# A change to a kernel

A Trainium2 kernel in Tile for eight cores. Each change is traced through the code before it is run; then its result is given, and at the end why.

## The inputs

From the reference program:

~~~python
D_MODEL = 2048
BATCH = 1
SEQ = 256
DEPTH = 1
EPS = 1e-6
CHUNK = 128
A_GROUPS = 8
A_WIDTH = 1024
A_GROUP_DIM = A_WIDTH // A_GROUPS
B_WIDTH = 1024
SHORT_CONV = 3
ATTN_HEADS = 8
ATTN_HEAD_DIM = 128
C_WIDTH = ATTN_HEADS * ATTN_HEAD_DIM
IDX_HEADS = 16
IDX_HEAD_DIM = 64
TOPK_MAX = 256
Q_BLOCK = 128
NUM_BUCKETS = 32
MAX_DISTANCE = 128
NEG_INF = -1e30
SECTION_SIZES = (
    A_WIDTH, A_WIDTH, A_WIDTH,
    B_WIDTH, B_WIDTH, B_WIDTH, B_WIDTH,
    C_WIDTH, C_WIDTH, C_WIDTH, C_WIDTH,
    IDX_HEADS * IDX_HEAD_DIM, IDX_HEAD_DIM, IDX_HEADS,
    D_MODEL, D_MODEL, D_MODEL,
)
IN_COLS = 18512
kernel_name = "hybrid_gated_sgu_shortconv_dsa"
_drawn_inputs = setup_float32
def setup_float32(seed: int = 0) -> dict:
    key = jax.random.key(0)
    ks = jax.random.split(key, 14)
    f32 = jnp.float32
    nrm = lambda k, shape, s: jax.random.normal(k, shape, f32) * s
    return {
        "x": nrm(ks[0], (BATCH, SEQ, D_MODEL), 1.0),
        "norm_g": 1.0 + nrm(ks[1], (DEPTH, D_MODEL), 0.02),
        "w_in": nrm(ks[2], (DEPTH, D_MODEL, IN_COLS), D_MODEL ** -0.5),
        "a_ws": nrm(ks[3], (DEPTH, A_GROUPS, CHUNK, CHUNK), CHUNK ** -0.5),
        "a_b": 1.0 + nrm(ks[4], (DEPTH, A_GROUPS, CHUNK), 0.1),
        "b_conv": nrm(ks[5], (DEPTH, SHORT_CONV, B_WIDTH), SHORT_CONV ** -0.5),
        "p_a": nrm(ks[6], (DEPTH, A_WIDTH, D_MODEL), A_WIDTH ** -0.5),
        "p_b": nrm(ks[7], (DEPTH, B_WIDTH, D_MODEL), B_WIDTH ** -0.5),
        "p_c": nrm(ks[8], (DEPTH, C_WIDTH, D_MODEL), C_WIDTH ** -0.5),
        "w_o": nrm(ks[9], (DEPTH, D_MODEL, D_MODEL), D_MODEL ** -0.5),
        "rel_bias": nrm(ks[10], (NUM_BUCKETS, ATTN_HEADS), 0.5),
        "final_g": 1.0 + nrm(ks[11], (D_MODEL,), 0.02),
    }
def setup_float32(seed=0):
    import zlib
    import numpy as np
    out = dict(_drawn_inputs(seed))
    spreads = {}
    factors = {'norm_g': 3.01, 'final_g': 8.444, 'a_b': 5.079, 'rel_bias': 4.338}
    for name, (base, spread) in spreads.items():
        noise = np.random.default_rng([zlib.crc32(name.encode()), seed]).standard_normal(out[name].shape)
        drawn = base * np.exp(spread * noise) if base else spread * noise
        out[name] = __import__('jax').numpy.asarray(drawn.astype(out[name].dtype))
    for name, factor in factors.items():
        out[name] = (out[name] * factor).astype(out[name].dtype)
    return out
def setup_inputs():
    return {k: jnp.asarray(v).astype(jnp.bfloat16) for k, v in setup_float32(0).items()}
~~~

## The kernel

This version passes the check below.

~~~python
import math
import ml_dtypes
import numpy as np
from concourse import bass, mybir
from concourse.libnrt import PhysicalAddress, get_dma_mask_from_physical, logical_to_physical_core_id
ALL = ("core_a", "core_b", "hbm")
BF = mybir.dt.bfloat16
F32 = mybir.dt.float32
ACT = mybir.ActivationFunctionType
ALU = mybir.AluOpType
AX = mybir.AxisListType
NEG = -1e30
GONE = -3e38
EVEN = (11264, 8192, 1024, 0, 2048, 6144)
ODD = (7168, 10240, 9216, 5120, 4096, 3072)
AHEAD = 9
EARLY = 20
LATE = 42
GATES = (12368, 14416, 16464)
def input_shard_spec():
    return {
        "a_ws": (None, ALL, None, None),
        "a_b": (None, ALL, None),
        "b_conv": (None, None, ALL),
        "p_a": (None, None, ALL),
        "p_b": (None, None, ALL),
        "p_c": (None, None, ALL),
        "w_o": (None, None, ALL),
        "rel_bias": (None, ALL),
        "final_g": (ALL,),
    }
def bf(a):
    return np.ascontiguousarray(np.asarray(a, dtype=np.float32).astype(ml_dtypes.bfloat16))
def bias_runs():
    n = 255 - np.arange(256)
    nf = np.maximum(n, 1).astype(np.float32)
    large = 16 + (np.log(nf / np.float32(16)) / np.float32(math.log(8.0)) * np.float32(16)).astype(np.int32)
    bucket = np.where(n < 16, n, np.minimum(large, 31))
    edges = [0] + [i for i in range(1, 256) if bucket[i] != bucket[i - 1]] + [256]
    return [(lo, hi, int(bucket[lo])) for lo, hi in zip(edges, edges[1:]) if bucket[lo] >= 16]
def consts():
    causal = np.where(np.arange(256)[None, :] <= np.arange(256)[:, None], 0.0, NEG)
    return bf(causal)
def send_pair(tc, cc, recv, src, dst):
    for arm in tc.SwitchCoreId([mybir.EngineType.Pool], n=128):
        base = arm.logical - arm.logical % 8
        me = arm.logical % 8
        phys = tuple(logical_to_physical_core_id(base + r, arm.node_id_4, trn_type="TRN2") for r in range(8))
        par = me & 1
        pa = PhysicalAddress.from_phys(phys[me ^ 1])
        m = get_dma_mask_from_physical(arm.pa.phys, phys[me ^ 1])
        cc.remote_dma_fused([bass.RemoteDMATransfer(dma_engine_mask=m, srcs=[src[:, 1 - par]], dsts=[bass.Dst(dst[:, par], rid=pa.rid, pnc=pa.pnc, write_sem=recv.sem)])])
    cc.wait_inc(recv, 16, acquire=[dst[:]])
class Stream:
    def __init__(self, nc, early, pool, sources, late):
        self.late = late
        self.early = early
        self.nc, self.pool, self.sources, self.tiles = nc, pool, sources, []
    def load(self, last):
        while len(self.tiles) <= min(last, len(self.sources) - 1):
            if len(self.tiles) < LATE:
                pool, name = (self.early, "e") if len(self.tiles) < EARLY else (self.pool, "w")
                t = pool.tile([128, 4, 256], BF, name=name)
            else:
                t = self.late.tile([128, 8, 256], BF, name=f"late{len(self.tiles) - LATE}")
            self.nc.sync.dma_start(out=t[:], in_=self.sources[len(self.tiles)])
            self.tiles.append(t)
    def get(self, i):
        self.load(i + (AHEAD if i >= EARLY else AHEAD - 3))
        return self.tiles[i]
def send_first(tc, cc, messages):
    for arm in tc.SwitchCoreId([mybir.EngineType.Pool], n=128):
        base = arm.logical - arm.logical % 8
        me = arm.logical % 8
        first = logical_to_physical_core_id(base, arm.node_id_4, trn_type="TRN2")
        pa = PhysicalAddress.from_phys(first)
        m = get_dma_mask_from_physical(arm.pa.phys, first)
        for recv, src, dst in messages:
            cc.remote_dma_fused([bass.RemoteDMATransfer(dma_engine_mask=m, srcs=[src], dsts=[bass.Dst(dst[:, me, 0:src.shape[1]], rid=pa.rid, pnc=pa.pnc, write_sem=recv.sem)])])
        if me == 0:
            for recv, src, dst in messages:
                cc.wait_inc(recv, 96, acquire=[dst[:]])
def kernel(tc, ins, outs):
    nc = tc.nc
    x, out = ins["x"][0], outs[0][0]
    w_in = ins["w_in"][0].rearrange("(k p) c -> p k c", p=128)
    causal_np = consts()
    causal_d = nc.inline_tensor(causal_np, name="causal_d")
    scratch = nc.dram_tensor("bias_rows", [23, 512], BF)
    with tc.sbuf_pool(name="sb", bufs=1) as sb, tc.sbuf_pool(name="we", bufs=7) as we, tc.sbuf_pool(name="wp", bufs=10) as wp, tc.sbuf_pool(name="lp", bufs=1) as lp, \
            tc.psum_pool(name="acc", bufs=3) as acc, tc.psum_pool(name="trp", bufs=2) as trp, tc.psum_pool(name="att", bufs=3) as att:
        def T(shape, dt, name):
            return sb.tile(shape, dt, name=name)
        rik = T([64, 8, 32], BF, "rik")
        rq = T([128, 8, 2, 32], BF, "rq")
        r1 = T([128, 2, 3, 256], BF, "r1")
        r2 = T([128, 2, 2, 256], BF, "r2")
        r3 = T([128, 2, 1, 256], BF, "r3")
        rk = T([80, 8, 32], F32, "rk")
        rmask = T([32, 8, 256], BF, "rmask")
        yall = [T([128, 8, 256], BF, f"yall{i}") for i in range(3)]
        mall = [T([128, 8, 128], BF, f"mall{i}") for i in range(4)]
        fin = [T([128, 8, 132], F32, f"fin{i}") for i in range(2)]
        fsq = T([128, 8, 3], F32, "fsq")
        g1 = T([128, 2, 3, 256], BF, "g1")
        g2 = T([128, 2, 2, 256], BF, "g2")
        g3 = T([128, 2, 1, 256], BF, "g3")
        wi_own = T([128, 2, 80], BF, "wi_own")
        xn = T([128, 4, 2, 512], BF, "xn")
        def load_x(eng, b):
            eng.dma_start(out=xn[:, b], in_=x[:, 512 * b:512 * b + 512].rearrange("(h p) c -> p h c", p=128))
        ident_t = T([128, 128], BF, "ident")
        ident = ident_t[:]
        rows = T([16, 128], BF, "rows")
        tapb = T([128, 3], BF, "tapb")
        load_x(nc.sync, 0)
        load_x(nc.scalar, 1)
        nc.scalar.dma_start(out=rows[:], in_=ins["norm_g"][0].rearrange("(k p) -> k p", p=128))
        nc.gpsimd.memset(ident, 0.0)
        nc.gpsimd.affine_select(out=ident, in_=ident, pattern=[[-1, 128]], compare_op=ALU.not_equal, fill=1.0, base=0, channel_multiplier=1)
        zeros = T([128, 512], BF, "zeros")
        nc.vector.memset(zeros[:], 0.0)
        frow = T([23, 512], BF, "frow")
        nc.vector.memset(frow[:, 256:512], NEG)
        warm = T([128, 8], F32, "warm")
        nc.vector.memset(warm[:], 0.0)
        nc.scalar.activation(out=warm[:, 0:1], in_=warm[:, 1:2], func=ACT.Tanh)
        pid = nc.sync.partition_id()
        par = pid % 2
        def pair_cols(j):
            return EVEN[j] + 128 * pid + par * (ODD[j] - EVEN[j] - 128)
        pieces = []
        for col in [pair_cols(j) for j in range(6)] + [g + 256 * pid for g in GATES]:
            pieces += [w_in[:, 4 * b:4 * b + 4, bass.ds(col, 256)] for b in range(4)]
        pieces[0:8] = [pieces[4 * n + b] for b in range(4) for n in range(2)]
        for name in ("p_a", "p_c", "p_b"):
            v = ins[name][0].rearrange("(r p) c -> p r c", p=128)
            pieces += [v[:, 4 * b:4 * b + 4, :] for b in range(2)]
        v = ins["w_o"][0].rearrange("(r p) c -> p r c", p=128)
        pieces += [v[:, 8 * b:8 * b + 8, :] for b in range(2)]
        st_ = Stream(nc, we, wp, pieces, lp)
        st_.load(1)
        load_x(nc.sync, 2)
        st_.load(3)
        load_x(nc.sync, 3)
        st_.load(4)
        rb = T([23, 32], BF, "rb")
        nc.sync.dma_start(out=rb[:], in_=ins["rel_bias"].rearrange("b o -> o b").to_broadcast([23, 32]))
        st_.load(5)
        nc.sync.dma_start(out=wi_own[:], in_=w_in[:, bass.ds(2 * pid, 2), 12288:12368])
        st_.load(6)
        fold = T([128, 128], BF, "fold")
        nc.vector.memset(fold[:], 0.0)
        with nc.allow_low_precision(reason="each sum has one term that is not zero"):
            nc.vector.tensor_reduce(out=fold[:, 0:32], in_=ident.rearrange("p (g j) -> p j g", g=4), axis=AX.X, op=ALU.add)
        for i in range(2):
            nc.vector.memset(fin[i][:], 0.0)
        nc.vector.memset(fin[0][:, 0, 130:131], 1e-6)
        nc.vector.memset(fsq[:], 0.0)
        nc.vector.memset(fsq[:, 0, 2:3], 1e-6)
        causal = T([32, 256], BF, "causal")
        ws = T([128, 128], BF, "ws")
        ab = T([128, 128], BF, "ab")
        with tc.manual_schedule(), tc.collective(replica_groups=[list(range(8))], shared_outs=[t[:] for t in (rik, rq, r1, r2, r3, rk, rmask, *yall, *mall, *fin, fsq)], sems=15) as cc:
            s = cc.sems
            def gather(dst, src, sem):
                cc.remote_dma_broadcast_einops(dst, src, remote_sem=sem, repeat="R p f -> S p R f")
                cc.wait_inc(sem, 16, acquire=[dst])
            ppid = nc.gpsimd.partition_id()
            idle = att.tile([128, 512], F32, name="at")
            for i in range(5):
                nc.tensor.matmul(idle[:], lhsT=zeros[:, 0:128], rhs=zeros[:], start=True, stop=True)
            mhalf = T([128, 2], F32, "mhalf")
            nc.gpsimd.memset(mhalf[:], -0.5)
            iwT = T([96, 32], F32, "iwT")
            iq = T([128, 2, 2, 4, 32], BF, "iq")
            for t in (iwT, iq):
                nc.gpsimd.memset(t[:], 0.0)
            xT = T([128, 16, 256], BF, "xT")
            ss = T([128, 2, 4], F32, "ss")
            junk = T([128, 512], BF, "junk")
            junk2 = T([128, 512], BF, "junk2")
            ps0, ps1 = [acc.tile([128, 2, 256], F32, name="ps") for _ in range(2)]
            def transposes(b):
                pool, name = ((trp, "tp"), (att, "at"))[b % 2]
                tiles = [pool.tile([128, 4, 256], BF, name=name) for _ in range(2)]
                for kk in range(4):
                    for h in range(2):
                        nc.tensor.transpose(tiles[kk % 2][:, kk // 2, 128 * h:128 * h + 128], xn[:, b, h, 128 * kk:128 * kk + 128], ident)
                return tiles
            def scaled(b, tiles):
                for kk in range(4):
                    k = 4 * b + kk
                    if kk % 2:
                        nc.scalar.activation(out=xT[:, k, :], in_=tiles[1][:, kk // 2, :], func=ACT.Copy, scale=gcol[:, k:k + 1])
                    else:
                        nc.vector.tensor_scalar(out=xT[:, k, :], in0=tiles[0][:, kk // 2, :], scalar1=gcol[:, k:k + 1], scalar2=None, op0=ALU.mult)
            def squares(b):
                nc.scalar.activation(out=junk[:], in_=xn[:, b, 0, :], func=ACT.Square, accum_out=ss[:, 0, b:b + 1])
                nc.vector.scalar_tensor_tensor(out=junk2[:], in0=xn[:, b, 1, :], scalar=1.0, in1=xn[:, b, 1, :], op0=ALU.mult, op1=ALU.mult, accum_out=ss[:, 1, b:b + 1])
            def part(ps, base, b, lo=0, hi=4):
                w = st_.get(base + b)
                for kk in range(lo, hi):
                    k = 4 * b + kk
                    for h in range(2):
                        nc.tensor.matmul(ps[:, h, :], lhsT=w[:, kk, 128 * h:128 * h + 128], rhs=xT[:, k, :], start=k == 0 and h == 0, stop=k == 15 and h == 1)
            t0 = transposes(0)
            gp = att.tile([128, 4, 256], BF, name="at")
            nc.tensor.transpose(gp[:, 0, 0:16], rows[0:16, :], ident[0:16, 0:16])
            gcol = T([128, 16], F32, "gcol")
            nc.vector.tensor_copy(out=gcol[:], in_=gp[:, 0, 0:16])
            scaled(0, t0)
            scaled(1, transposes(1))
            squares(0)
            squares(1)
            def both(b):
                part(ps0, b, b)
                part(ps1, b + 1, b)
            both(0)
            scaled(2, transposes(2))
            squares(2)
            both(1)
            squares(3)
            scaled(3, transposes(3))
            both(2)
            part(ps0, 3, 3, 0, 2)
            s2 = T([128, 2], F32, "s2")
            nc.vector.tensor_reduce(out=s2[:], in_=ss[:], axis=AX.X, op=ALU.add)
            nc.vector.tensor_scalar(out=s2[:], in0=s2[:], scalar1=1.0 / 2048, scalar2=1e-6, op0=ALU.mult, op1=ALU.add)
            rstd = T([128, 2], F32, "rstd")
            nc.gpsimd.tensor_tensor(out=rstd[:], in0=s2[:], in1=mhalf[:], op=ALU.pow)
            xk = T([128, 2, 256], BF, "xk")
            nc.gpsimd.tensor_copy(out=xk[:], in_=xT[:, bass.ds(ppid * 2, 2), :])
            xown = T([128, 2, 256], BF, "xown")
            nc.gpsimd.tensor_copy(out=xown[:], in_=xn[:, bass.ds(ppid // 2, 1), :, bass.ds((ppid % 2) * 256, 256)].rearrange("p o h c -> p (o h) c"))
            nc.sync.dma_start(out=causal[:], in_=causal_d[bass.ds(pid * 32, 32), :])
            nc.sync.dma_start(out=ws[:], in_=ins["a_ws"][0, 0])
            rep = T([128, 2, 32], F32, "rep")
            nc.vector.tensor_copy(out=rep[:], in_=rstd[:].unsqueeze(2).to_broadcast([128, 2, 32]))
            rept = T([128, 2, 32], F32, "rept")
            nc.vector.transpose(out=rept[:].rearrange("p h q -> p (h q)"), in_=rep[:].rearrange("p h q -> p (h q)"))
            rbc = T([128, 256], F32, "rbc")
            for a in range(4):
                row = rbc[0:32].rearrange("p (h a q) -> p h a q", h=2, a=4)[:, :, a, :]
                if a < 2:
                    nc.vector.tensor_copy(out=row, in_=rept[32 * a:32 * a + 32])
                else:
                    nc.scalar.activation(out=row, in_=rept[32 * a:32 * a + 32], func=ACT.Copy)
            nc.vector.tensor_copy(out=rbc[32:64], in_=rbc[0:32])
            nc.scalar.activation(out=rbc[64:96], in_=rbc[0:32], func=ACT.Copy)
            nc.vector.tensor_copy(out=rbc[96:128], in_=rbc[0:32])
            rbc2 = rbc[:].unsqueeze(1).to_broadcast([128, 2, 256])
            def evac(dst, ps):
                nc.vector.tensor_tensor(out=dst, in0=ps, in1=rbc2, op=ALU.mult)
            nc.sync.dma_start(out=tapb[:], in_=ins["b_conv"][0].rearrange("t c -> c t"))
            kp = att.tile([128, 512], F32, name="at")
            for k in range(2):
                nc.tensor.matmul(kp[0:80, 0:256], lhsT=wi_own[:, k, :], rhs=xk[:, k, :], start=k == 0, stop=k == 1)
            kpart = T([80, 256], F32, "kpart")
            nc.scalar.activation(out=kpart[:], in_=kp[0:80, 0:256], func=ACT.Copy)
            cc.remote_dma_broadcast_einops(rk[:], kpart[:], remote_sem=s[13], rearrange="R p (S q) -> S p R q")
            cc.wait_inc(s[13], 16, acquire=[rk[:]])
            part(ps0, 3, 3, 2, 4)
            evac(g1[:, :, 0, :], ps0[:])
            cc.remote_dma_broadcast_einops(rq[:], g1[:, :, 0, :], remote_sem=s[1], rearrange="R p h (S q) -> S p R h q")
            cc.wait_inc(s[1], 16, acquire=[rq[:]])
            part(ps1, 4, 3)
            evac(g1[:, :, 1, :], ps1[:])
            def section(base):
                ps = acc.tile([128, 2, 256], F32, name="ps")
                for b in range(4):
                    part(ps, base, b)
                return ps
            ps2 = acc.tile([128, 2, 256], F32, name="ps")
            def part2(b):
                w = st_.get(8 + b)
                for kk in range(4):
                    k = 4 * b + kk
                    for t in range(2):
                        nc.tensor.matmul(ps2[:, t, :], lhsT=xT[:, k, 128 * t:128 * t + 128], rhs=w[:, kk, :], start=k == 0 and t == 0, stop=k == 15 and t == 1)
            part2(0)
            part2(1)
            iko = T([64, 32], BF, "iko")
            with nc.allow_low_precision(reason="the sums of eight float32 terms are rounded once"):
                nc.vector.tensor_reduce(out=iko[:], in_=rk[0:64].rearrange("p r q -> p q r"), axis=AX.X, op=ALU.add)
                nc.vector.tensor_reduce(out=iwT[64:80, :], in_=rk[64:80].rearrange("p r q -> p q r"), axis=AX.X, op=ALU.add)
            gather(rik[:], iko[:], s[0])
            for lo, hi, bucket in bias_runs():
                nc.gpsimd.tensor_copy(out=frow[:, lo:hi], in_=rb[:, bucket:bucket + 1].to_broadcast([23, hi - lo]))
            nc.gpsimd.tensor_copy(out=frow[:, 240:256], in_=rb[:, 15::-1])
            wsm = T([128, 128], BF, "wsm")
            nc.gpsimd.affine_select(out=wsm[:], in_=ws[:], pattern=[[-1, 128]], compare_op=ALU.is_ge, fill=0.0, base=0, channel_multiplier=1)
            part2(2)
            iwt = T([32, 32], F32, "iwt")
            nc.vector.transpose(out=iwt[:], in_=iwT[64:96, :])
            hw = T([128, 4], F32, "hw")
            for a in range(4):
                nc.vector.tensor_copy(out=hw[32 * a:32 * a + 32, :], in_=iwt[:, 4 * a:4 * a + 4])
            part2(3)
            for t in range(2):
                nc.scalar.activation(out=g1[:, :, 2, 128 * t:128 * t + 128], in_=ps2[:, t, :].rearrange("p (h c) -> p h c", h=2), func=ACT.Copy, scale=rstd[:, t:t + 1])
            send_pair(tc, cc, s[2], g1, r1)
            nc.gpsimd.tensor_copy(out=r1[:, bass.ds(ppid % 2, 1)], in_=g1[:, bass.ds(ppid % 2, 1)])
            bias = T([128, 256], BF, "bias")
            masked = [T([128, 128], BF, "masked0"), T([128, 256], BF, "masked1")]
            ikT = T([128, 256], BF, "ikT")
            for t in range(2):
                nc.vector.tensor_tensor(out=ikT[64 * t:64 * t + 64, :], in0=rik[:].rearrange("p r f -> p (r f)"), in1=rbc[0:64, :], op=ALU.mult)
            for t in range(2):
                half = slice(64 * t, 64 * t + 64)
                nc.vector.tensor_copy(out=iq[half, t], in_=rq[half, 0:8:2].rearrange("p r h q -> p h r q"))
            relu = T([128, 4, 256], BF, "relu")
            ps3 = acc.tile([128, 2, 256], F32, name="ps")
            part(ps3, 12, 0)
            part(ps3, 12, 1, 0, 2)
            for t in range(2):
                rs = att.tile([128, 512], F32, name="at")
                for h in range(2):
                    nc.tensor.matmul(rs[:, 256 * h:256 * h + 256], lhsT=iq[:, t, h].rearrange("p r q -> p (r q)"), rhs=ikT[:], start=True, stop=True)
                nc.scalar.activation(out=relu[:, t::2, :], in_=rs[:].rearrange("p (a b) -> p a b", a=2), func=ACT.Relu)
            heads = [T([128, 256], F32, f"heads{g}") for g in range(3)] + [T([128, 256], BF, "heads3")]
            for n, g in enumerate((0, 2, 1, 3)):
                if n == 0:
                    nc.vector.tensor_scalar(out=heads[0][:], in0=relu[:, g, :], scalar1=hw[:, g:g + 1], scalar2=None, op0=ALU.mult)
                else:
                    nc.vector.scalar_tensor_tensor(out=heads[n][:], in0=relu[:, g, :], scalar=hw[:, g:g + 1], in1=heads[n - 1][:], op0=ALU.mult, op1=ALU.add)
            part(ps3, 12, 1, 2, 4)
            nc.sync.dma_start(out=scratch[:, :], in_=frow[:])
            tp = trp.tile([128, 4, 256], BF, name="tp")
            nc.tensor.transpose(tp[:, 0, 0:128], wsm[:], ident)
            taps = T([128, 3], F32, "taps")
            nc.gpsimd.tensor_copy(out=taps[:], in_=tapb[:])
            wsT = T([128, 128], BF, "wsT")
            nc.scalar.activation(out=wsT[:], in_=tp[:, 0, 0:128], func=ACT.Copy)
            nc.scalar.dma_start(out=ab[:], in_=ins["a_b"][0].to_broadcast([128, 128]))
            part(ps3, 12, 2)
            part(ps3, 12, 3, 0, 3)
            qT, kT, cz, cv, av = r1[:, 1, 0, :], r1[:, 0, 1, :], r1[:, 1, 1, :], r1[:, 1, 2, :], r1[:, 0, 2, :]
            sps = att.tile([128, 512], F32, name="at")
            nc.tensor.matmul(sps[:, 0:128], lhsT=qT[:, 0:128], rhs=kT[:, 0:128], start=True, stop=True)
            nc.tensor.matmul(sps[:, 128:384], lhsT=qT[:, 128:256], rhs=kT, start=True, stop=True)
            mp = att.tile([128, 512], F32, name="at")
            for n in range(2):
                nc.tensor.matmul(mp[:, 128 * n:128 * n + 128], lhsT=av[:, 128 * n:128 * n + 128], rhs=wsT[:], start=True, stop=True)
            sp = att.tile([128, 512], F32, name="at")
            nc.tensor.matmul(sp[:, 0:256], lhsT=fold[:], rhs=heads[3][:], start=True, stop=True)
            score = T([32, 256], F32, "score")
            nc.vector.tensor_tensor(out=score[:], in0=sp[0:32, 0:256], in1=causal[:], op=ALU.add)
            part(ps3, 12, 3, 3, 4)
            top = T([32, 8], F32, "top")
            for i in range(8):
                nc.vector.max(out=top[:], in_=score[:])
                nc.vector.match_replace(out=score[:], in_to_replace=top[:], in_values=score[:], imm_value=GONE)
                if i == 4:
                    evac(g2[:, :, 0, :], ps3[:])
            mask = T([32, 256], BF, "mask")
            nc.vector.tensor_scalar(out=mask[:], in0=score[:], scalar1=-2e38, scalar2=NEG, op0=ALU.is_gt, op1=ALU.mult)
            gather(rmask[:], mask[:], s[4])
            def silu2(z, name):
                t = T([128, 256], BF, "t" + name)
                nc.scalar.activation(out=t[:], in_=z, func=ACT.Tanh, scale=0.5)
                o = T([128, 256], BF, "s" + name)
                nc.vector.scalar_tensor_tensor(out=o[:], in0=t[:], scalar=1.0, in1=z, op0=ALU.add, op1=ALU.mult)
                return o
            sz = silu2(cz, "c")
            mix = T([128, 2, 128], F32, "mix")
            nc.vector.tensor_tensor(out=mix[:], in0=mp[:, 0:256].rearrange("p (n t) -> p n t", n=2), in1=ab[:].unsqueeze(1).to_broadcast([128, 2, 128]), op=ALU.add)
            ps4 = acc.tile([128, 2, 256], F32, name="ps")
            part(ps4, 16, 0)
            part(ps4, 16, 1)
            nc.sync.dma_start(out=bias[:], in_=bass.AP(scratch, 127, [[504, 16], [511, 8], [1, 256]]))
            part(ps4, 16, 2)
            part(ps4, 16, 3)
            evac(g2[:, :, 1, :], ps4[:])
            send_pair(tc, cc, s[3], g2, r2)
            nc.gpsimd.tensor_copy(out=r2[:, bass.ds(ppid % 2, 1)], in_=g2[:, bass.ds(ppid % 2, 1)])
            au, az, bx, bcg = r2[:, 0, 0, :], r2[:, 0, 1, :], r2[:, 1, 0, :], r2[:, 1, 1, :]
            bz, bbg = r3[:, 0, 0, :], r3[:, 1, 0, :]
            cx = T([128, 258], F32, "cx")
            nc.gpsimd.memset(cx[:, 0:2], 0.0)
            nc.gpsimd.tensor_tensor(out=cx[:, 2:258], in0=bcg, in1=bx, op=ALU.mult)
            ps5 = section(20)
            lg = T([128, 384], F32, "lg")
            nmx = T([128, 2], F32, "nmx")
            sm = T([128, 2], F32, "sm")
            pr = T([128, 384], BF, "pr")
            pn = T([128, 384], BF, "pn")
            HALVES = ((0, 128), (128, 256))
            def mask_rows(h, a):
                own = slice(32 * a, 32 * a + 32)
                lo = 128 * (1 - h)
                n = HALVES[h][1]
                nc.vector.tensor_tensor(out=masked[h][own, :], in0=bias[own, lo:lo + n], in1=rmask[:, a + 4 * h, 0:n], op=ALU.add)
            def logits(h):
                lo, n = HALVES[h]
                nc.vector.scalar_tensor_tensor(out=lg[:, lo:lo + n], in0=sps[:, lo:lo + n], scalar=128 ** -0.5, in1=masked[h][:], op0=ALU.mult, op1=ALU.add)
            def exps(h):
                lo, n = HALVES[h]
                nc.vector.tensor_reduce(out=nmx[:, h:h + 1], in_=lg[:, lo:lo + n], axis=AX.X, op=ALU.max, negate=True)
                nc.scalar.activation(out=pr[:, lo:lo + n], in_=lg[:, lo:lo + n], func=ACT.Exp, bias=nmx[:, h:h + 1], accum_out=sm[:, h:h + 1])
            for a in range(4):
                mask_rows(0, a)
            logits(0)
            mask_rows(1, 0)
            mask_rows(1, 1)
            exps(0)
            mask_rows(1, 2)
            mask_rows(1, 3)
            logits(1)
            exps(1)
            evac(g3[:, :, 0, :], ps5[:])
            send_pair(tc, cc, s[6], g3, r3)
            nc.gpsimd.tensor_copy(out=r3[:, bass.ds(ppid % 2, 1)], in_=g3[:, bass.ds(ppid % 2, 1)])
            nc.vector.reciprocal(out=sm[:], in_=sm[:])
            sa = silu2(az, "a")
            for h, (lo, n) in enumerate(HALVES):
                nc.scalar.activation(out=pn[:, lo:lo + n], in_=pr[:, lo:lo + n], func=ACT.Copy, scale=sm[:, h:h + 1])
            nc.vector.tensor_tensor(out=sa[:], in0=sa[:], in1=au, op=ALU.mult)
            ya = T([128, 256], BF, "ya")
            nc.vector.tensor_tensor(out=ya[:], in0=mix[:].rearrange("p n t -> p (n t)"), in1=sa[:], op=ALU.mult)
            cc.remote_dma_broadcast_einops(yall[0][:], ya[:], remote_sem=s[5], repeat="R p f -> S p R f")
            cv1 = T([128, 256], F32, "cv1")
            nc.scalar.activation(out=cv1[:], in_=cx[:, 0:256], func=ACT.Copy, scale=taps[:, 0:1])
            tg = [None] * 3
            def gate(i, ps):
                if i < 2:
                    gf = lp.tile([128, 8, 256], BF, name=f"late{i}")[:, 0:4].bitcast(F32).rearrange("p (a b) c -> p a (b c)", a=2)
                else:
                    gf = T([128, 2, 256], F32, f"gf{i}")[:]
                evac(gf, ps[:])
                tg[i] = T([128, 2, 256], BF, f"tg{i}")
                nc.scalar.activation(out=tg[i][:], in_=gf, func=ACT.Tanh, scale=0.5)
            psg = section(24)
            psh = acc.tile([128, 2, 256], F32, name="ps")
            part(psh, 28, 0)
            part(psh, 28, 1)
            part(psh, 28, 2, 0, 2)
            tp = trp.tile([128, 4, 256], BF, name="tp")
            tpf = tp[:].rearrange("p a b -> p (a b)")
            for i in range(3):
                nc.tensor.transpose(tpf[:, 128 * i:128 * i + 128], pn[:, 128 * i:128 * i + 128], ident)
            part(psh, 28, 2, 2, 4)
            part(psh, 28, 3, 0, 1)
            pT = T([128, 384], BF, "pT")
            nc.vector.tensor_copy(out=pT[:], in_=tpf[:, 0:384])
            op = att.tile([128, 512], F32, name="at")
            nc.tensor.matmul(op[:, 0:128], lhsT=cv[:, 0:128], rhs=pT[:, 0:128], start=True, stop=True)
            nc.tensor.matmul(op[:, 128:256], lhsT=cv[:, 0:128], rhs=pT[:, 128:256], start=True, stop=False)
            nc.tensor.matmul(op[:, 128:256], lhsT=cv[:, 128:256], rhs=pT[:, 256:384], start=False, stop=True)
            def tap(i):
                nc.vector.scalar_tensor_tensor(out=cv1[:], in0=cx[:, i:i + 256], scalar=taps[:, i:i + 1], in1=cv1[:], op0=ALU.mult, op1=ALU.add)
            tap(1)
            tap(2)
            yc = T([128, 256], BF, "yc")
            nc.vector.tensor_tensor(out=yc[:], in0=op[:, 0:256], in1=sz[:], op=ALU.mult)
            cc.remote_dma_broadcast_einops(yall[2][:], yc[:], remote_sem=s[5], repeat="R p f -> S p R f")
            cc.wait_inc(s[5], 32, acquire=[yall[0][:], yall[2][:]])
            sb_ = silu2(bz, "b")
            nc.vector.tensor_tensor(out=sb_[:], in0=sb_[:], in1=bbg, op=ALU.mult)
            yb = T([128, 256], BF, "yb")
            nc.vector.tensor_tensor(out=yb[:], in0=cv1[:], in1=sb_[:], op=ALU.mult)
            gather(yall[1][:], yb[:], s[12])
            gate(0, psg)
            part(psh, 28, 3, 1, 4)
            gate(1, psh)
            gate(2, section(32))
            nc.scalar.activation(out=warm[:, 2:3], in_=tg[2][:, 0, 0:1], func=ACT.Sqrt, scale=0.0)
            x4 = T([128, 256], BF, "x4")
            nc.gpsimd.tensor_scalar(out=x4[:], in0=xown[:, 1, :], scalar1=4.0, scalar2=None, op0=ALU.mult)
            fg = T([128, 256], BF, "fg")
            nc.scalar.dma_start(out=fg[:], in_=ins["final_g"][:].unsqueeze(0).to_broadcast([128, 256]))
            terms = {}
            def project(h, t, n):
                i = (0, 2, 1)[n]
                tok = slice(128 * h, 128 * h + 128)
                ps = acc.tile([128, 2, 256], F32, name="ps") if n == 0 else att.tile([128, 2, 256], F32, name="at")
                for r in range(8):
                    w = st_.get(36 + 2 * n + r // 4)
                    nc.tensor.matmul(ps[:, 0, 0:128], lhsT=w[:, r % 4, 128 * t:128 * t + 128], rhs=yall[i][:, r, tok], start=r == 0, stop=r == 7)
                term = T([128, 128], F32, f"term{h}{t}{i}")
                nc.vector.scalar_tensor_tensor(out=term[:], in0=tg[i][:, t, tok], scalar=1.0, in1=ps[:, 0, 0:128], op0=ALU.add, op1=ALU.mult)
                if n == 1:
                    nc.vector.tensor_tensor(out=term[:], in0=terms[h, t][:], in1=term[:], op=ALU.add)
                if n < 2:
                    terms[h, t] = term
                    return
                mT = T([128, 128], BF, f"mT{h}{t}")
                nc.vector.tensor_tensor(out=mT[:], in0=terms[h, t][:], in1=term[:], op=ALU.add)
                recv = s[8 + t] if h else s[7]
                cc.remote_dma_broadcast_einops(mall[2 * h + t][:], mT[:], remote_sem=recv, repeat="R p f -> S p R f")
                if h:
                    cc.wait_inc(recv, 16, acquire=[mall[2 + t][:]])
                elif t:
                    cc.wait_inc(recv, 32, acquire=[mall[0][:], mall[1][:]])
            for h, t, n in [(0, t, n) for t in range(2) for n in range(2)] + [(0, 0, 2), (0, 1, 2)] + [(1, t, n) for t in range(2) for n in range(3)]:
                project(h, t, n)
            for h in range(2):
                msg = T([128, 132], F32, f"msg{h}")
                body = msg[:, 0:128].bitcast(BF)
                sums = T([128, 2], F32, "sums") if h else msg[:, 128:130]
                edge = 160
                for i, c in enumerate((slice(0, edge), slice(edge, 256))):
                    po = acc.tile([128, 2, 256], F32, name="ps")
                    pc = po[:, 0, c]
                    last = h == 1 and i == 1
                    if last:
                        nc.tensor.matmul(pc, lhsT=ident, rhs=x4[:, c], start=True, stop=False)
                    for t in range(2):
                        for r in range(8):
                            w = st_.get(LATE + r // 4).rearrange("p (r t) c -> p r t c", t=2)
                            nc.tensor.matmul(pc, lhsT=mall[2 * h + t][:, r, :], rhs=w[:, r % 4, t, c], start=not last and t == 0 and r == 0, stop=t == 1 and r == 7)
                    squared = T([128, c.stop - c.start], BF, f"squared{h}{i}")
                    if last:
                        nc.scalar.activation(out=squared[:], in_=pc, func=ACT.Square, scale=0.25 * 2048 ** -0.5, accum_out=sums[:, i:i + 1])
                        nc.vector.scalar_tensor_tensor(out=body[:, c], in0=pc, scalar=0.25, in1=fg[:, c], op0=ALU.mult, op1=ALU.mult)
                    else:
                        res = T([128, c.stop - c.start], F32, f"res{h}{i}")
                        nc.vector.scalar_tensor_tensor(out=res[:], in0=pc, scalar=0.25, in1=xown[:, h, c], op0=ALU.mult, op1=ALU.add)
                        nc.scalar.activation(out=squared[:], in_=res[:], func=ACT.Square, scale=2048 ** -0.5, accum_out=sums[:, i:i + 1])
                        nc.vector.tensor_tensor(out=body[:, c], in0=res[:], in1=fg[:, c], op=ALU.mult)
                send_first(tc, cc, [(s[10], msg[:, 0:130], fin[0])] if h == 0 else [(s[11], sums[:], fsq), (s[14], msg[:, 0:128], fin[1])])
            for h in range(2):
                st = T([128, 1], F32, f"st{h}")
                nc.vector.tensor_reduce(out=st[:], in_=fsq[:] if h else fin[0][:, :, 128:131], axis=AX.XY, op=ALU.add)
                nc.vector.reciprocal(out=st[:], in_=st[:])
                nc.scalar.activation(out=st[:], in_=st[:], func=ACT.Sqrt)
                o = T([128, 8, 256], BF, f"o{h}")
                for lo, hi in ((0, 2), (2, 4), (4, 8)):
                    nc.vector.tensor_scalar(out=o[:, lo:hi], in0=fin[h][:, lo:hi, 0:128].bitcast(BF), scalar1=st[:], scalar2=None, op0=ALU.mult)
                    nc.sync.dma_start(out=out[128 * h:128 * h + 128, 256 * lo:256 * hi], in_=o[:, lo:hi, :].rearrange("p r f -> p (r f)"))
~~~

## The check

Each version is built for the chip and then run in the instruction-level simulator with its race detector on. The run must end, and the outputs must be finite and agree with the reference within bounds. A version can fail by a data race, a semaphore race, a deadlock, NaN or inf, wrong values, a read of memory that it has not written, or a refusal by the build. The simulator fills memory that was never written with NaN and refuses most reads of bytes that still belong to an earlier tile. Tile gives a tile its slot at its first write; tiles of one tag take their slots in the order in which the code first writes them, while other ready work may be reordered; a deadlock over slots is found when the kernel is built. The race detector takes semaphore waits and drains, with what follows from them, as order. Queue order serves between TensorE's matmuls and transposes, except in the row-tile case below; on another engine it does not order a compute instruction's write after an earlier compute instruction's read, whatever the distance. It also counts as data races, when nothing orders them, two engines on one PSUM bank and 32-partition quadrant, reads included; two matmuls from different row tiles of one tiling mode into one bank and quadrant; and two Pool instructions in which different Q7 cores both read or both write the same 16 partitions, the cores being counted from each operand's start partition. A wait on an engine's compute instruction covers its earlier compute instructions. Most reads of SBUF or PSUM bytes last written under another tensor's name are refused, padding included.

## Change 1, to the kernel above

~~~diff
--- before.py
+++ after.py
@@ -111,11 +111,11 @@
             eng.dma_start(out=xn[:, b], in_=x[:, 512 * b:512 * b + 512].rearrange("(h p) c -> p h c", p=128))
         ident_t = T([128, 128], BF, "ident")
         ident = ident_t[:]
-        rows = T([16, 128], BF, "rows")
+        rows = T([32, 64], BF, "rows")
         tapb = T([128, 3], BF, "tapb")
         load_x(nc.sync, 0)
         load_x(nc.scalar, 1)
-        nc.scalar.dma_start(out=rows[:], in_=ins["norm_g"][0].rearrange("(k p) -> k p", p=128))
+        nc.scalar.dma_start(out=rows[:], in_=ins["norm_g"][0].rearrange("(r c) -> r c", c=64))
         nc.gpsimd.memset(ident, 0.0)
         nc.gpsimd.affine_select(out=ident, in_=ident, pattern=[[-1, 128]], compare_op=ALU.not_equal, fill=1.0, base=0, channel_multiplier=1)
         zeros = T([128, 512], BF, "zeros")
@@ -205,10 +205,16 @@
                     for h in range(2):
                         nc.tensor.matmul(ps[:, h, :], lhsT=w[:, kk, 128 * h:128 * h + 128], rhs=xT[:, k, :], start=k == 0 and h == 0, stop=k == 15 and h == 1)
             t0 = transposes(0)
-            gp = att.tile([128, 4, 256], BF, name="at")
-            nc.tensor.transpose(gp[:, 0, 0:16], rows[0:16, :], ident[0:16, 0:16])
+            cols = T([32, 64], BF, "cols")
+            nc.vector.transpose(out=cols[:], in_=rows[:])
             gcol = T([128, 16], F32, "gcol")
-            nc.vector.tensor_copy(out=gcol[:], in_=gp[:, 0, 0:16])
+            for g in range(4):
+                quarter = gcol[32 * g:32 * g + 32, :]
+                lo = 32 * (g % 2)
+                if g % 2:
+                    nc.scalar.activation(out=quarter, in_=cols[:, lo + g // 2:lo + 32:2], func=ACT.Copy)
+                else:
+                    nc.vector.tensor_copy(out=quarter, in_=cols[:, lo + g // 2:lo + 32:2])
             scaled(0, t0)
             scaled(1, transposes(1))
             squares(0)
~~~

### Trace

1. The diff, in order.
 - Hunk 1: `rows` goes from [16, 128] to [32, 64] BF in pool `sb`. Its DMA on the scalar queue now reads `norm_g` as `(r c) -> r c` with c=64.
 - Hunk 2: the `att` tile `gp` (tag "at") and its TensorE transpose go. A new SBUF tile `cols` [32, 64] BF is filled by `nc.vector.transpose`. `gcol` [128, 16] F32 is written in four partition quarters, g=0 and 2 by VectorE and g=1 and 3 by ScalarE, where one VectorE copy wrote it before. No semaphore of `s` is touched.

2. The load. `norm_g[0]` has 2048 elements and 32*64 = 2048, so the view fits the tile exactly: `rows[r, c]` = G[64r + c]. Each row is a contiguous 128-byte run. Every one of the 32 partitions and 64 columns is written under the name `rows`, so the transpose, which reads `rows[:]`, meets no unwritten byte. The queue is ACT's, as before, and the transfer neither casts nor transposes.

3. What does the VectorE transpose give for a 32 x 64 operand: one 64 x 32 matrix, or two blocks? The Trainium skill's Vector engine page says that this path transposes 32x32 blocks independently. The kernel relies on the same reading in `nc.vector.transpose(out=rept..., in_=rep...)`: there `rept[32a+i, 32h+j]` = `rep[32a+j, 32h+i]`, and the later copies into `rbc` need exactly that. So `cols[i, 32b+j]` = `rows[j, 32b+i]` = G[64j + 32b + i], for b in 0, 1. Output and input shapes match, both sides are 32 multiples, and both are BF, so no cast is involved. The operand is legal.

4. The index arithmetic by hand. The consumer needs `gcol[p, k]` = G[128k + p], because `xT[:, k, :]` holds channels 128k to 128k+127 on its partitions. Put p = 32g + i.
 - g=0: lo=0, slice `0:32:2`, columns 0, 2, ..., 30, 16 of them. Column 2k has b=0, j=2k, giving G[128k + i]. Needed: G[128k + i].
 - g=1: lo=32, slice `32:64:2`, b=1, j=2k, giving G[128k + 32 + i]. Needed: the same.
 - g=2: lo=0, slice `1:32:2`, columns 1, 3, ..., 31, 16 of them, b=0, j=2k+1, giving G[128k + 64 + i]. Needed: the same.
 - g=3: lo=32, slice `33:64:2`, columns 33 to 63, b=1, j=2k+1, giving G[128k + 96 + i]. Needed: the same.
 For k=15, g=3, i=31 the index is 1920+127 = 2047, the last gain. Each quarter has 16 columns on both sides. The gains are BF values widened to F32, as before, so the numbers equal the old ones.

5. Are the copies legal across partitions? Each reads partitions 0 to 31 and writes a block starting at 0, 32, 64 or 96. VectorE does this in `rbc[32:64]` from `rbc[0:32]`, and ScalarE in `rbc[64:96]` from `rbc[0:32]`; a start of 96 with 32 partitions ends at 128. The steps stay in the free dimension, at step 2 inside 64 elements. An odd column starts at 2 bytes past a 4-byte boundary, which for BF in SBUF is element aligned. Each instruction has one SBUF input, so the hang condition for two SBUF inputs in different quadrants is not met. ScalarE's Copy needs no other table set, since the skill lists copy as filler in every set.

6. Could two engines on `gcol` race? The writes cover disjoint partitions: 0-31 and 64-95 by VectorE, 32-63 and 96-127 by ScalarE. `scaled` then reads all 128 partitions on both engines: VectorE reads what ScalarE wrote, and the reverse. These are ordinary accesses to one tile, and Tile records the read-after-write and emits the waits. `manual_schedule` fixes the order; the kernel's plain tile dependencies elsewhere, such as `rbc` built by both engines and read by `evac`, have no hand-written waits. The chain is rows DMA, transpose, copies, `scaled(0)`: no cycle. `cols`, `rows` and `gcol` are written once, so no write follows an earlier read.

7. Did the removed block carry a wait that others used? The TensorE transpose waited for the `rows` DMA and for `ident`. `transposes(0)` itself reads `ident` and stands before it, so TensorE's dependency on the identity remains. `rows` is not read by TensorE any more. Nothing else used `gp`.

8. Does losing one "at" tile disturb the three `att` slots? The first writes are now idle, t1a, t1b, t3a, t3b, kp, rs, rs, sps, mp, sp, op, and then the projection tiles.
 - t1a and t1b take the two free slots. t3a takes idle's, free after the five TensorE matmuls.
 - t3b and kp need t1a and t1b, whose readers are in `scaled(1)`, issued before on VectorE and ScalarE.
 - The two rs tiles need t3a and t3b, read by `scaled(3)`; sps needs kp, read by the `kpart` copy.
 - mp and sp need the rs tiles, read by the Relu copies; op needs one of sps, mp and sp, whose readers (the `score` add, the `mix` add, `logits(0)` and `logits(1)`) stand earlier on VectorE and depend on nothing from op.
 Every release comes from an instruction written earlier, so no deadlock arises. From t3b on, the order of first writes is the same as in the old list.

9. PSUM. Still 3+2+3 = 8 banks. Each "at" reader reads only regions written under its own name: t1a and t1b write both 256-column groups they are read from; kp writes [0:80, 0:256] and is read there. The one narrow-K transpose, over 16 rows, is gone, so no row-tile meeting is added.

10. Space. Per partition `rows` falls from 256 to 128 bytes and `cols` adds 128: the sum is unchanged. The names `cols` and `rows` are each unique in `sb`.

11. Weighing. Values, slots, orders and operands all close. The riskiest new access is the strided read `cols[:, lo + g // 2:lo + 32:2]`, closed by the block identity G[64j+32b+i] with j = 2k + g//2 and b = g%2. The forecast is that the version passes; the remaining doubt is the builder's treatment of a BF VectorE transpose.

Verdict before the run: it passes the check (chance of passing: 92 in 100).

### Result

The version passed the check.

## Why change 1 passed

A near version read memory that it had not written, or went out of bounds:

~~~text
concourse.bass_interp.WorkerFailure: Worker process crashed during simulation: 1 (exit code 1), 2 (exit code 1), 3 (exit code 1), 4 (exit code 1), 5 (exit code 1), 6 (exit code 1), 7 (exit code 1), 8 (exit code 1)
Worker 1 raised ValueError: rows_138: access pattern [[2048, 2], [1, 2048]] at element offset 0, with 2-byte elements, spans bytes [0, 4096) of each partition, counted from the tensor's first byte there, but the tensor's bytes there are [0, 256). On trn2 a run past the end does not wrap into the next partition: it lands on whatever is allocated after the tensor in the same one. Keep the access inside the tensor, or allocate one tensor that covers the whole range
[cut]
~~~

From that version to this one:

~~~diff
--- before.py
+++ after.py
@@ -112,9 +112,9 @@
         ident_t = T([128, 128], BF, "ident")
         ident = ident_t[:]
-        rows = T([32, 128], BF, "rows")
+        rows = T([32, 64], BF, "rows")
         tapb = T([128, 3], BF, "tapb")
         load_x(nc.sync, 0)
         load_x(nc.scalar, 1)
-        nc.scalar.dma_start(out=rows[:].rearrange("(a k) p -> a k p", a=2), in_=ins["norm_g"][0].rearrange("(k p) -> k p", p=128).unsqueeze(0).to_broadcast([2, 16, 128]))
+        nc.scalar.dma_start(out=rows[:], in_=ins["norm_g"][0].rearrange("(r c) -> r c", c=64))
         nc.gpsimd.memset(ident, 0.0)
         nc.gpsimd.affine_select(out=ident, in_=ident, pattern=[[-1, 128]], compare_op=ALU.not_equal, fill=1.0, base=0, channel_multiplier=1)
@@ -206,13 +206,14 @@
                         nc.tensor.matmul(ps[:, h, :], lhsT=w[:, kk, 128 * h:128 * h + 128], rhs=xT[:, k, :], start=k == 0 and h == 0, stop=k == 15 and h == 1)
             t0 = transposes(0)
-            cols = T([32, 128], BF, "cols")
+            cols = T([32, 64], BF, "cols")
             nc.vector.transpose(out=cols[:], in_=rows[:])
             gcol = T([128, 16], F32, "gcol")
-            for b in range(4):
-                part_ = gcol[32 * b:32 * b + 32, :]
-                if b % 2:
-                    nc.scalar.activation(out=part_, in_=cols[:, 32 * b:32 * b + 16], func=ACT.Copy)
+            for g in range(4):
+                quarter = gcol[32 * g:32 * g + 32, :]
+                lo = 32 * (g % 2)
+                if g % 2:
+                    nc.scalar.activation(out=quarter, in_=cols[:, lo + g // 2:lo + 32:2], func=ACT.Copy)
                 else:
-                    nc.vector.tensor_copy(out=part_, in_=cols[:, 32 * b:32 * b + 16])
+                    nc.vector.tensor_copy(out=quarter, in_=cols[:, lo + g // 2:lo + 32:2])
             scaled(0, t0)
             scaled(1, transposes(1))
~~~

The place most likely to break is the load of `rows` and the index arithmetic that undoes its layout. The near version filled 32 partitions by viewing the tile as `rows[:].rearrange("(a k) p -> a k p", a=2)`. That puts a step of 16 partitions in dim 0 and leaves the single-partition step in a later dim. The message prints the result: pattern `[[2048, 2], [1, 2048]]`, spanning bytes [0, 4096) of each partition where `rows` has [0, 256). The rule comes from the message and from the Trainium skill's DMA page: the partition is taken from dim 0 only, and later steps run on inside the same row.

Here `out=rows[:]` is the plain tile, and `rearrange("(r c) -> r c", c=64)` reshapes the DRAM side only: 32 rows of 64 elements, 2048 in all, so every byte is written.

The other risk is order. VectorE transposes 32x32 blocks, so `cols[i, 32b+j]` holds element 64j+32b+i. The slice `cols[:, lo + g // 2:lo + 32:2]` picks b = g%2 and j = 2k + g//2, giving 128k+32g+i, which is what `gcol` needs on partition 32g+i. Each slice has 16 columns inside 64.

Dropping `gp` shortens the "at" sequence, and each later tile still waits only on readers written before it.

The trace in hindsight. The forecast was right. Step 4 decided it, with step 2 covering the load and step 3 the block reading of the transpose; recounted, the four quarters give 128k+i, +32, +64 and +96, ending at 2047. Step 2 showed the tile full but did not discuss the partition rule that broke the near version.

Step 8's conclusion that no deadlock arises also holds. In the old list `gp` was first written between idle and t1a, so t1b followed idle and t3a followed `gp`; now t1b takes a free slot and t3a follows idle. From t3b on the predecessors are the same in both lists: t3b follows t1a, and kp follows t1b.

The pass settles the doubt about a BF VectorE transpose in the build and simulator; a chip run is not run.

To carry over. When a load is reshaped to fill more partitions, check that the SBUF side takes its partitions from dim 0 alone with the regrouping on the DRAM side, then follow one element through the 32x32 block transpose to its consumer.
